# A change to a kernel

A Trainium2 kernel in raw Bass. Each change is traced through the code before it is run; then its result is given, and at the end why.

## The inputs

From the reference program:

~~~python
D_MODEL = 1024
BATCH = 1
SEQ = 2048
DEPTH = 2
DEC_BATCH = 8
DEC_SEQ = 1
PAST_LEN = 2048
PAGE_SIZE = 128
D_MIX = D_MODEL
A_HEADS = 8
A_KV_HEADS = 2
A_HEAD_DIM = 64
A_GROUP = A_HEADS // A_KV_HEADS
A_WIDTH = A_HEADS * A_HEAD_DIM
KV_WIDTH = A_KV_HEADS * A_HEAD_DIM
WINDOW = 128
BLOCK = 128
ROPE_THETA = 10000.0
B_WIDTH = D_MIX // 4
B_HEAD_DIM = 64
B_HEADS = B_WIDTH // B_HEAD_DIM
DECAY_LORA = 32
AAA_LORA = 32
B_SHIFT = 3 * B_WIDTH + DECAY_LORA + AAA_LORA
LNX_EPS = 1e-5 * 8 ** 2
C_WIDTH = D_MIX - A_WIDTH - B_WIDTH
C_BLOCKS = 4
C_BLOCK_DIM = C_WIDTH // C_BLOCKS
CONV_W = 4
LRU_C = 8.0
EPS = 1e-6
IN_SIZES = (A_WIDTH, KV_WIDTH, KV_WIDTH, A_WIDTH, B_SHIFT, B_WIDTH, C_WIDTH, C_WIDTH)
P_IN = sum(IN_SIZES)
IN_OFFSETS = tuple(int(o) for o in np.cumsum(IN_SIZES)[:-1])
B_OFFSETS = (B_WIDTH, 2 * B_WIDTH, 3 * B_WIDTH, 3 * B_WIDTH + DECAY_LORA)
kernel_name = "hymba_swa_rwkv7_rglru_step"
~~~

The reference program's inputs, by name, type and shape:

~~~text
x_prompt: float32 [1, 2048, 1024]
x_sample: float32 [8, 1, 1024]
c_prompt: float32 [1, 1024]
c_sample: float32 [8, 1024]
cache_swa_k: float32 [2, 8, 128, 2, 64]
cache_swa_v: float32 [2, 8, 128, 2, 64]
state_rwkv_shift: float32 [2, 8, 832]
state_rwkv_wkv: float32 [2, 8, 4, 64, 64]
state_lru_conv: float32 [2, 8, 3, 256]
state_lru_h: float32 [2, 8, 256]
norm_pre: float32 [2, 1024]
norm_post: float32 [2, 1024]
w_mod: float32 [2, 1024, 3072]
b_mod: float32 [2, 3072]
w_in: float32 [2, 1024, 2880]
w_out: float32 [2, 1024, 1024]
attn_sinks: float32 [2, 8]
rwkv_mu: float32 [2, 832]
rwkv_w0: float32 [2, 256]
rwkv_w_up: float32 [2, 32, 256]
rwkv_a0: float32 [2, 256]
rwkv_a_up: float32 [2, 32, 256]
rwkv_k_k: float32 [2, 256]
rwkv_k_a: float32 [2, 256]
rwkv_r_k: float32 [2, 4, 64]
rwkv_lnx_w: float32 [2, 256]
rwkv_lnx_b: float32 [2, 256]
lru_conv_w: float32 [2, 4, 256]
lru_conv_b: float32 [2, 256]
lru_gate_a_w: float32 [2, 4, 64, 64]
lru_gate_a_b: float32 [2, 256]
lru_gate_x_w: float32 [2, 4, 64, 64]
lru_gate_x_b: float32 [2, 256]
lru_lambda: float32 [2, 256]
~~~

## The kernel

This version passes the check below. Parts that the changes do not touch are left out, as marked.

~~~python
from contextlib import ExitStack
import numpy as np
import concourse.bass as bass
from concourse import mybir
ALU = mybir.AluOpType
ACT = mybir.ActivationFunctionType
F32 = mybir.dt.float32
BF16 = mybir.dt.bfloat16
AX_X = mybir.AxisListType.X
P = 128
D = 1024
KC = D // P
SEQ = 2048
NT = SEQ // P
DEPTH = 2
# ... lines 16 to 24 left out
LORA = 32
# ... lines 26 to 30 left out
ROOT_D = float(D) ** 0.5
LRU_C = 8.0
DECAY = float(np.exp(-0.5))
NEG = -1e30
PIN = 2880
C_R, C_K, C_V, C_WA, C_KA, C_Q, C_XC, C_VA, C_GB, C_GC, C_GA = (
# ... lines 37 to 42 left out
NPRM = sum(n for _, n in PRM.values())
# ... lines 44 to 53 left out
def BEFORE(n):
    return n + 1
def STEP(n, k, per):
    return n * per + (per + k)
class Link:
# ... lines 59 to 66 left out
    def end(self):
        assert self.k == self.per, (self.sem, self.k, self.per)
def over(ap, axis, count):
    v = ap.unsqueeze(axis)
    shape = list(v.shape)
    shape[axis] = count
    return v.to_broadcast(shape)
TILE_SEMS = """x_squared x_root xn_ready xT_lo xT_hi hT_lo hT_hi
 rk_mm wka_mm wka_out waT_mm v_mm rk_out pB_ready q_mm q_out xs_ready carried tw_ready lora_mm vbT_mm vst_ready
 sq_ready kksum_mm sgw_ready a_ready cum_ready exps_ready bonus_in bd_ready bonus_mm bonus_out
 gA_mm gB_mm gC_mm ntn_ready q_init g_ready gC_ready btT_mm bt_out
 xv_mm xv_out conv_ready lru_mm gates_ready lru_exps lru_t lru_root yC_ready kknorm
 gbc_mm gbc_out ga_mm ga_copied ga_out
 rope_ready qT_mm qT_ready kT_ready
 s0_mm s1_mm neg0 neg1 es0 es1 exp0 exp1 den0 den1 pn0 pn1 pT0_mm pT1_mm pT0_act pT0_dve pT1_act pT1_dve pv0_mm pv_mm yA_ready window_moved
 y_mm y_sums y_root yn_ready ynT_mm yB_ready ytm_ready
 s_mm o0_mm o1_mm o_squared o_root o_ready""".split()
TILE_STEPS = {"inv_mm": 5, "inv_act": 5, "inv_dve": 5, "q_mm5": 5, "q_dve": 5, "rh_ready": 2, "rh_mm": 2, "u_mm": 2,
              "u_act": 2, "s_ready": 2, "sp_ready": 2}
ACT_SEMS = """kknorm lru_root hT_lo x_squared rk_out wka_out pB_ready q_out xv_out tw_ready sgw_ready a_ready
 exps_ready gbc_out inv_act bt_out gates_ready lru_exps qT_ready kT_ready ga_copied ga_out es0 es1 exp0 exp1
 u_act pT0_act pT1_act o_squared hT_hi""".split()
PE_SEMS = [k for k in TILE_SEMS + list(TILE_STEPS) if k.endswith("_mm") or k in ("xT_lo", "xT_hi", "q_mm5")]
POOL_SEMS = "x_root y_root o_root pn0 pn1 sp_ready".split()
DVE_SEMS = [k for k in TILE_SEMS + list(TILE_STEPS) if k not in PE_SEMS + ACT_SEMS + POOL_SEMS]
PE_STEPS = """ssq_mm proj_mm perm_mm lora_mm kk_mm lru_mm bonus_mm sa_mm vb_mm sr_mm s_mm mean_mm var_mm pt_mm pv_mm o_mm
 ossq_mm""".split()
ACT_STEPS = """root silu tw sig w kknorm gates lru_exps lru_root exp yroot oroot""".split()
DVE_STEPS = """sq ms h proj xs u kksq bonus_in skk vdiag bonus qrows s_new sr y neg ysq lru_t var pd h_new pt ys osq oms""".split()
SAMPLE_SEMS = ("pe", "act", "dve", "x_s", "in_small", "kv_in", "stored")
def AT(step, l):
    steps = next(x for x in (PE_STEPS, ACT_STEPS, DVE_STEPS) if step in x)
    return l * len(steps) + steps.index(step) + 1
DCHUNKS = [(128 * j, 128) for j in range(6)] + [(C_WA, 64), (C_KA, 128)] + [(C_Q + 128 * j, 128) for j in range(4)] + \
    [(C_XC, 128), (C_XC + 128, 128), (C_VA, 128), (C_GB, 128), (C_GB + 128, 128), (C_GC, 128), (C_GC + 128, 128)] + \
    [(C_GA + 128 * j, 128) for j in range(4)]
DGROUPS = ((C_R, 512, (0, 1, 2, 3)), (C_V, 448, (4, 5, 6, 7)), (C_Q, 512, (8, 9, 10, 11)), (C_XC, 384, (12, 13, 14)),
# ... lines 104 to 109 stand in the diff
POOL_T = 3
DVE_T, DVE_L, DVE_D = 22, 14, 50
def program(nc, d):
    with ExitStack() as ctx:
# ... lines 114 to 117 left out
        Win = sb("w_in", [P, KC, PIN])
        Wout = sb("w_out", [P, KC, D])
        prm = sb("prm", [P, NPRM])
        cst = sb("cst", [P, NCST])
        lora = sb("lora", [2 * LORA, 4 * P])
        gatew = sb("gatew", [P, 4, P])
        mod = sb("mod", [P, 24, 1 + B])
        gs = sb("gs", [P, KC, 1 + B])
        gpc = sb("gpc", [P, KC, 1 + B])
        gp = sb("gp", [P, D])
# ... lines 128 to 132 left out
        xa = sb("xa", [P, D])
        hT = sb("hT", [P, 2, KC, P])
# ... lines 135 to 144 left out
        RB = sb("RB", [P, 1024])
        small = sb("small", [P, 64])
# ... lines 147 to 163 left out
        Sp = sb("sp", [P, 2, PAIRS, HD])
# ... lines 165 to 168 left out
        xsT = sb("xsT", [P, KC, B])
# ... lines 170 to 185 left out
        Pm = RA[:, :].rearrange("p (j s k) -> p j s k", j=2, k=256)
        PT = RB[:, :].rearrange("p (f s q) -> p f s q", f=2, q=P)
        rot = RB[:, 0:640]
        s = {k: sem("s_" + k) for k in TILE_SEMS + list(TILE_STEPS)}
        smp = {k: sem("d_" + k) for k in SAMPLE_SEMS}
        L = {k: sem("l_" + k) for k in (
            "const", "prm", "win", "wout", "wmod0", "wmod1", "wmod2", "wmod3", "wmod4", "wmod5", "mod_mm", "modT_mm", "row_mm", "row_out", "silu_c", "mod_out", "gpc", "gp_mm",
            "gp_out", "sp1", "sp2", "sp3", "cleared", "settled", "padded", "cast", "state", "x_in", "rope_in", "xr_in", "y_out",
            "dve_t", "dve_w", "dve_x", "pool_t", "pool_x", "pool_w", "act_t", "dve_l", "act_l", "zeros", "layer_end", "dve_d")}
        at = [0]
        def view(n, *shape):
            v = RA[:, at[0]:at[0] + n]
            at[0] += n
            if len(shape) == 2:
                v = v.rearrange("p (a b) -> p a b", b=shape[1])
# ... lines 201 to 236 left out
        wmod = [v.rearrange("p (k c) -> p k c", c=P) for v in (
            RA[:, 0:1024], RA[:, 1024:2048], W1[:, :, :].rearrange("p a b -> p (a b)"),
            W2[:, :, :].rearrange("p a b -> p (a b)"), xr, RB[:, :])]
        wmod_in = [L["wmod%d" % b] for b in range(NWM)]
        def par(name, rows=P):
            o, n = PRM[name]
            return prm[0:rows, o:o + n]
# ... lines 244 to 246 left out
        ident = con("ident")
        ones = con("ones")
        rowbuf = [hT[:, 0, 4 * b:4 * b + 4, :].rearrange("p k t -> p (k t)") for b in range(2)]
        PS = {k: ctx.enter_context(nc.psum_tensor(k, [P, 512], F32))
              for k in ("G0", "G1", "M0", "M1", "M2", "M3", "M4", "M5")}
        G0, G1, M0, M1, M2, M3, M4, M5 = PS["G0"], PS["G1"], PS["M0"], PS["M1"], PS["M2"], PS["M3"], PS["M4"], PS["M5"]
# ... lines 253 to 255 left out
        def _(sp):
            sp.sem_inc(L["y_out"], 16)
            sp.sem_inc(L["state"], 16)
# ... lines 259 to 265 stand in the diff
                def rows(x, i):
                    return x[bass.ds(i * P, P), :]
                def load_x(i):
                    sp.dma_start(xa[:, :], rows(src, i)).then_inc(L["x_in"], 16)
                def load_rope(i, n):
                    sp.wait_ge(s["rope_ready"], BEFORE(n))
                    sp.dma_start(rope[:, :], d["rope"][i]).then_inc(L["rope_in"], 16)
                def residual_and_store(i, n):
# ... lines 274 to 276 left out
                    sp.dma_start(rows(dst, i), ob).then_inc(L["y_out"], 16)
                sp.wait_ge(L["layer_end"], l + 1)
# ... lines 279 to 286 stand in the diff
                with sp.Fori(0, NT - 2) as i:
                    n = l * NT + i
# ... lines 289 to 298 left out
                sp.wait_ge(L["y_out"], (l + 1) * NT * 16 + 16)
                for buf, x in ((dcst, d["dcst"]), (dshift, d["shift_s"][l]), (dconv, d["conv_s"][l]), (dh0, d["h_s"][l])):
                    sp.dma_start(buf, x).then_inc(smp["in_small"], 16)
                for k in range(4):
# ... lines 303 to 308 stand in the diff
                sp.dma_start(d["vo_s"][l], pj[:, 14, :]).then_inc(smp["stored"], 16)
                sp.dma_start(d["shifto_s"][l], pj[:, 0:7, :]).then_inc(smp["stored"], 16)
                sp.dma_start(d["convo_s"][l], dcnew).then_inc(smp["stored"], 16)
                sp.wait_ge(smp["dve"], AT("s_new", l))
                sp.dma_start(d["wkvo_s"][l], dS).then_inc(smp["stored"], 16)
# ... lines 314 to 321 stand in the diff
            sp.dma_start(d["y_s"], xsT[:, :, :]).then_inc(smp["x_s"], 16)
            sp.wait_ge(smp["x_s"], 32)
            sp.wait_ge(L["state"], DEPTH * 96 + 16)
            sp.wait_ge(smp["stored"], DEPTH * 96)
            sp.wait_ge(L["y_out"], DEPTH * NT * 16 + 16)
        @block.tensor
        def _(pe):
# ... lines 329 to 337 left out
            def channels(out, H, col, width):
                for k in range(KC):
                    last = mm(out[0:width, :], Win[:, k, col:col + width], H[:, k, :], start=k == 0, stop=k == KC - 1)
                return last
            def column_groups(out, lhs, rhs):
                for k in range(KC):
# ... lines 344 to 350 stand in the diff
                        last = mm(out[0:width, column:column + rows], rowbuf[group % 2][:, start:start + width],
                                  fold[:, 0:rows], start=True, stop=True)
                    return last
                def mod_channels(g):
                    return to_channels(g, g, M0, 1 + B, [(P * j, P, 9 * (4 * g + j)) for j in range(4)])
                pe.wait_ge(L["padded"], l + 1)
                pe.wait_ge(L["const"], 48)
                pe.wait_ge(L["layer_end"], l + 1)
                for q in range(24):
                    pe.wait_ge(wmod_in[q % NWM], (l * (24 // NWM) + (q // NWM + 1)) * 16)
                    g, j = q // 4, q % 4
                    column_groups((G0, G1)[g % 2][:, P * j:P * j + P], cpad, lambda k: wmod[q % NWM][:, k, :])\
                        .then_inc(L["mod_mm"], 1)
# ... lines 364 to 376 stand in the diff
                        last = T(G0[:, P * k:P * k + P], xa[:, P * k:P * k + P])
                    last.then_inc(s["xT_lo"], 1)
# ... lines 379 to 383 left out
                def fill_rk(m, H):
                    pe.wait_ge(s["hT_hi"], DONE(m))
                    pe.wait_ge(s["gbc_out"], BEFORE(m))
# ... lines 387 to 389 left out
                def fill_wka(m, H):
                    pe.wait_ge(s["pT1_act"], BEFORE(m))
                    fill(M0, H, C_WA, 192, range(KC)).then_inc(s["wka_mm"], 1)
                def fill_v(m, H):
                    pe.wait_ge(s["yA_ready"], BEFORE(m))
                    channels(G1[:, 0:P], H, C_V, P)
                    pe.wait_ge(s["wka_out"], DONE(m))
                    pe.wait_ge(s["pT1_dve"], BEFORE(m))
                    pe.sem_inc(L["settled"], 1)
                    T(M1[0:64, 256:256 + P], wab[:, :]).then_inc(s["waT_mm"], 1)
                    channels(G1[:, P:2 * P], H, C_V + P, P).then_inc(s["v_mm"], 1)
                def front(m):
                    pe.wait_ge(s["xs_ready"], DONE(m))
                    pe.wait_ge(s["pT1_dve"], BEFORE(m))
                    T(M1[:, 0:P], xs[:, 4, :])
                    T(M1[:, P:2 * P], xs[:, 5, :]).then_inc(s["vbT_mm"], 1)
                    pe.wait_ge(s["tw_ready"], DONE(m))
                    pe.wait_ge(s["pT1_act"], BEFORE(m))
# ... lines 408 to 414 left out
                    pe.wait_ge(s["ytm_ready"], BEFORE(m))
                    mm(M2[:, 0:256], ones, tmp, start=True, stop=True).then_inc(s["kksum_mm"], 1)
                def tile(n, b, ahead, next2):
# ... lines 418 to 421 left out
                    fill(G1[:, 2 * P:3 * P], H, C_VA, P, range(KC)).then_inc(s["xv_mm"], 1)
# ... lines 423 to 429 left out
                    fill(G0, H, C_Q, 512, range(6, KC)).then_inc(s["q_mm"], 1)
                    pe.wait_ge(s["bonus_in"], DONE(n))
                    pe.wait_ge(s["xv_out"], DONE(n))
                    mm(G1[:, 0:256], ones, bonv[:, :], start=True, stop=True).then_inc(s["bonus_mm"], 1)
# ... lines 434 to 443 left out
                    pe.wait_ge(s["gates_ready"], DONE(n))
                    pe.wait_ge(s["o_ready"], BEFORE(n))
# ... lines 446 to 572 left out
                    pe.wait_ge(L["zeros"], l + 1)
                    pe.wait_ge(s["inv_act"], STEP(n, 5, 5))
                    pe.wait_ge(s["inv_dve"], STEP(n, 5, 5))
                    scores(1, M0, M1).then_inc(s["s1_mm"], 1)
# ... lines 577 to 585 left out
                    pe.wait_ge(s["pn0"], DONE(n))
                    probs(0, M3, M4).then_inc(s["pT0_mm"], 1)
# ... lines 588 to 591 left out
                    pe.wait_ge(s["pn1"], DONE(n))
                    probs(1, M0, M1).then_inc(s["pT1_mm"], 1)
                    next_state(1)
                    outputs(1).then_inc(s["y_mm"], 1)
                    pe.wait_ge(s["pT0_act"], DONE(n))
                    pe.wait_ge(s["pT0_dve"], DONE(n))
                    pe.wait_ge(s["ga_copied"], DONE(n))
                    values(0).then_inc(s["pv0_mm"], 1)
                    gates(3).then_inc(s["gbc_mm"], 1)
                    pe.wait_ge(s["pT1_act"], DONE(n))
                    pe.wait_ge(s["pT1_dve"], DONE(n))
                    values(1).then_inc(s["pv_mm"], 1)
# ... lines 604 to 615 left out
                    pe.wait_ge(s["yA_ready"], DONE(n))
                    pe.wait_ge(s["yB_ready"], DONE(n))
                    def project(h, o):
                        for k in range(KC):
# ... lines 620 to 637 stand in the diff
                tile(l * NT + NT - 2, 0, True, False)
                tile(l * NT + NT - 1, 1, False, False)
                one = con("reset")[:, 1:2].to_broadcast([P, P])
                pe.wait_ge(s["o1_mm"], BEFORE((l + 1) * NT))
# ... lines 642 to 649 left out
                for g, (col, width, _) in enumerate(DGROUPS):
                    column_groups((G0, G1)[g % 2][:, 0:width], dhp, lambda k: Win[:, k, col:col + width])\
                        .then_inc(L["row_mm"], 1)
# ... lines 653 to 662 left out
                mm(M2[:, 0:16], ones, dq1[:, :], start=True, stop=True).then_inc(smp["pe"], 1)
# ... lines 664 to 687 left out
                mm(M0[:, 0:16], ones, dyv[:, :], start=True, stop=True).then_inc(smp["pe"], 1)
                pe.wait_ge(smp["dve"], AT("ysq", l))
                mm(M0[:, 16:32], ones, dq1[:, :], start=True, stop=True).then_inc(smp["pe"], 1)
# ... lines 691 to 701 left out
                for h in range(2):
                    column_groups((G0, G1)[h], ysp, lambda k: Wout[:, k, 512 * h:512 * h + 512])\
                        .then_inc(L["row_mm"], 1)
# ... lines 705 to 708 left out
                for k in range(KC):
                    last = mm(M4[:, 0:B], one, dsq[:, k, :], start=k == 0, stop=k == KC - 1)
                last.then_inc(smp["pe"], 1)
        @block.scalar
        def _(act):
            for name in ACT_SEMS:
# ... lines 715 to 748 stand in the diff
                        last = A(H[:, k, :], G0[:, P * k:P * k + P], ACT.Identity, bias=mod[:, k, 0:1],
                                 scale=gs[:, k, 0:1])
                    last.then_inc(s["hT_lo"], 1)
# ... lines 752 to 757 left out
                def copy_rk(m):
                    act.wait_ge(s["rk_mm"], DONE(m))
                    act.wait_ge(s["carried"], BEFORE(m))
                    A(pB[:, 0:4, 1:P + 1], G0[:, :].rearrange("p (c t) -> p c t", c=4), ACT.Copy).then_inc(s["rk_out"], 1)
                def copy_wka(m):
                    act.wait_ge(s["wka_mm"], DONE(m))
                    A(qk[:, 512:640], M0[:, 64:192], ACT.Copy)
                    A(wab[:, :], M0[:, 0:64], ACT.Copy).then_inc(s["wka_out"], 1)
                def copy_v(m):
# ... lines 767 to 769 left out
                    A(pB[:, 4:6, 1:P + 1], G1[:, 0:256].rearrange("p (c t) -> p c t", c=2), ACT.Copy).then_inc(s["pB_ready"], 1)
# ... lines 771 to 774 left out
                def decays(m):
                    act.wait_ge(s["lora_mm"], DONE(m))
                    act.wait_ge(s["y_mm"], BEFORE(m))
                    act.wait_ge(s["ynT_mm"], BEFORE(m))
# ... lines 779 to 786 left out
                    A(kkv, M2[:, 0:256], ACT.Sqrt).then_inc(s["kknorm"], 1)
# ... lines 788 to 790 left out
                    A(Ex, cx, ACT.Exp, scale=-DECAY).then_inc(s["exps_ready"], 1)
                def tile(n, b, ahead, next2):
                    act.wait_ge(s["xv_mm"], DONE(n))
                    act.wait_ge(s["conv_ready"], BEFORE(n))
                    A(xcb[:, :, 3:P + 3], G1[:, 0:256].rearrange("p (c t) -> p c t", c=2), ACT.Copy)
                    act.wait_ge(s["window_moved"], BEFORE(n))
                    A(Vt[:, 1, :], G1[:, 256:384], ACT.Copy).then_inc(s["xv_out"], 1)
# ... lines 798 to 801 left out
                    last.then_inc(s["gates_ready"], 1)
                    act.wait_ge(s["gates_ready"], DONE(n))
                    act.wait_ge(s["q_mm"], DONE(n))
                    A(qk[:, 0:512], G0[:, :], ACT.Copy).then_inc(s["q_out"], 1)
                    def power(level):
# ... lines 807 to 812 left out
                        A(NW[half[0], w:], M0[half[0], 256 * w:512].rearrange("p (w u c) -> p w u c", u=U, c=CH),
                          ACT.Copy).then_inc(s["inv_act"], 1)
# ... lines 815 to 821 left out
                    last.then_inc(s["bt_out"], 1)
                    power(2)
                    act.wait_ge(L["y_out"], n * 16 + 16)
# ... lines 825 to 830 left out
                    A(la2, laa, ACT.Square).then_inc(s["lru_exps"], 1)
                    power(3)
                    act.wait_ge(s["qT_mm"], DONE(n))
                    A(kT[:, P:2 * P], M3[:, 0:P], ACT.Copy).then_inc(s["kT_ready"], 1)
                    A(qT[:, :, :], M4[:, :].rearrange("p (c t) -> p c t", c=4), ACT.Copy).then_inc(s["qT_ready"], 1)
# ... lines 836 to 838 left out
                    if ahead:
                        h_lo(n + 1, hT[:, 1 - b])
                    act.wait_ge(s["ga_mm"], DONE(n))
                    A(stB[:, :], G1[:, :], ACT.Copy).then_inc(s["ga_copied"], 1)
                    power(5)
                    if ahead:
                        h_hi(n + 1, hT[:, 1 - b])
                    def exps(j, neg, es, done):
                        act.wait_ge(neg, DONE(n))
                        A(small[:, 40 + 4 * j:44 + 4 * j], small[:, 32 + 4 * j:36 + 4 * j], ACT.Exp).then_inc(es, 1)
                        for k in range(4):
                            last = A(Pm[:, j, k, :], Pm[:, j, k, :], ACT.Exp,
                                     bias=small[:, 16 + 4 * j + k:17 + 4 * j + k], scale=SCALE,
                                     accum_out=small[:, 24 + 4 * j + k:25 + 4 * j + k])
                        last.then_inc(done, 1)
                    def solved(m):
                        act.wait_ge(s["u_mm"], STEP(n, m + 1, 2))
                        for r, o in zip(half, HB):
                            last = A(Ub[r], o[r, 0:P].rearrange("p (a b) -> p a b", a=2), ACT.Copy)
                        last.then_inc(s["u_act"], 1)
                    exps(0, s["neg0"], s["es0"], s["exp0"])
                    solved(0)
                    exps(1, s["neg1"], s["es1"], s["exp1"])
                    act.wait_ge(s["pT0_mm"], DONE(n))
                    A(PT[:, 0, :, :], M3[:, :].rearrange("p (k q) -> p k q", k=4), ACT.Copy).then_inc(s["pT0_act"], 1)
                    solved(1)
                    act.wait_ge(s["pT1_mm"], DONE(n))
                    act.wait_ge(s["pv0_mm"], DONE(n))
                    A(PT[:, 0, :, :], M0[:, :].rearrange("p (k q) -> p k q", k=4), ACT.Copy).then_inc(s["pT1_act"], 1)
                    act.wait_ge(s["ga_copied"], DONE(n))
                    A(stB[:, :], stB[:, :], ACT.Silu).then_inc(s["ga_out"], 1)
                    act.wait_ge(s["gbc_mm"], DONE(n))
                    act.wait_ge(s["o1_mm"], BEFORE(n))
# ... lines 872 to 878 stand in the diff
                        copy_wka(n + 1)
                        copy_v(n + 1)
                        low_rank(n + 1)
                    act.wait_ge(s["o0_mm"], DONE(n))
                    A(RB[:, 0:512], M5[:, :], ACT.Square, accum_out=small[:, 3:4])
                    if ahead:
# ... lines 885 to 896 stand in the diff
                tile(l * NT + NT - 2, 0, True, False)
                tile(l * NT + NT - 1, 1, False, False)
# ... lines 899 to 911 left out
                A(dw[:, :, :], dw[:, :, :], ACT.Exp, scale=-DECAY).then_inc(smp["act"], 1)
                act.wait_ge(smp["pe"], AT("kk_mm", l))
                A(dkk[:, :], M2[:, 0:16], ACT.Sqrt).then_inc(smp["act"], 1)
# ... lines 915 to 926 left out
                act.wait_ge(smp["dve"], AT("neg", l))
                A(dm[0:64, 5:6], dm[0:64, 3:4], ACT.Exp)
                A(Pd[0:64, :], M4[0:64, 0:P + 1], ACT.Exp, bias=dm[0:64, 2:3], scale=SCALE,
                  accum_out=dm[0:64, 4:5]).then_inc(smp["act"], 1)
# ... lines 931 to 935 left out
        def _(pool):
            for name in POOL_SEMS:
                pool.sem_inc(s[name], TILE_STEPS.get(name, 1))
            tt, ts = nc.gpsimd.tensor_tensor, nc.gpsimd.tensor_scalar
            link = Link(pool, L["pool_t"], POOL_T)
            xlink = Link(pool, L["pool_x"], 1)
# ... lines 942 to 948 stand in the diff
                    pool.sem_inc(L["pool_w"], 1)
                    xlink(ts(small[:, 1:2], small[:, 0:1], D * EPS, None, ALU.add))
                    tt(small[:, 7:8], small[:, 1:2], minus, ALU.pow).then_inc(s["x_root"], 1)
                    xlink.end()
                def tile(n, next2):
# ... lines 954 to 958 left out
                    pool.wait_ge(s["exps_ready"], DONE(n))
                    pool.wait_ge(s["s_ready"], STEP(n, 0, 2))
                    decayed(0)
                    pool.wait_ge(s["den0"], DONE(n))
                    tt(Pm[:, 0], Pm[:, 0], over(small[:, 24:28], 2, 256), ALU.mult).then_inc(s["pn0"], 1)
                    pool.wait_ge(s["s_ready"], STEP(n, 1, 2))
                    decayed(1)
                    pool.wait_ge(s["den1"], DONE(n))
                    tt(Pm[:, 1], Pm[:, 1], over(small[:, 28:32], 2, 256), ALU.mult).then_inc(s["pn1"], 1)
                    pool.wait_ge(s["y_sums"], DONE(n))
                    pool.sem_inc(L["pool_w"], 1)
                    link(ts(small[:, 56:60], small[:, 52:56], HD * LNX_EPS, None, ALU.add))
                    tt(small[:, 56:60], small[:, 56:60], minus.to_broadcast([P, 4]), ALU.pow).then_inc(s["y_root"], 1)
# ... lines 972 to 975 left out
                    pool.sem_inc(L["pool_w"], 1)
                    link(ts(small[:, 5:6], small[:, 5:6], D * EPS, None, ALU.add))
                    tt(small[:, 60:61], small[:, 5:6], minus, ALU.pow).then_inc(s["o_root"], 1)
# ... lines 979 to 986 left out
        def _(dve):
            for name in DVE_SEMS:
                dve.sem_inc(s[name], TILE_STEPS.get(name, 1))
            tt, stt, ts = nc.vector.tensor_tensor, nc.vector.scalar_tensor_tensor, nc.vector.tensor_scalar
            cp, red, rcp, ms = nc.vector.tensor_copy, nc.vector.tensor_reduce, nc.vector.reciprocal, nc.vector.memset
            dve.wait_ge(L["const"], 48)
# ... lines 993 to 998 left out
            ms(xs[:, :, :], 0.0).then_inc(L["cleared"], 1)
            dve.wait_ge(L["cleared"], 1)
            dve.wait_ge(L["cast"], 2)
            link = Link(dve, L["dve_t"], DVE_T)
            front = Link(dve, L["dve_x"], DVE_X)
# ... lines 1004 to 1010 stand in the diff
                cp(cpad[:, :, 0:1 + B], cT[:, :, :]).then_inc(L["padded"], 1)
                dve.wait_ge(L["state"], l * 96 + 16)
# ... lines 1013 to 1017 left out
                ms(hcar[:, :], 0.0)
                ms(flag[:, :], 1.0)
# ... lines 1020 to 1036 stand in the diff
                dve.wait_ge(L["sp2"], 2 * l + 1)
                ll(ts(spc[:, 2, :], spc[:, 1, :], 1.0, None, ALU.add))
                ll(ts(spc[:, 3, :], spc[:, 2, :], -1.0, None, ALU.add))
                ts(spc[:, 4, :], spc[:, 3, :], 0.0, None, ALU.is_equal).then_inc(L["sp3"], 1)
# ... lines 1041 to 1045 left out
                ll(tt(spc[:, 6, :], spc[:, 6, :], spc[:, 5, :], ALU.mult))
                ll(tt(spc[:, 7, :], spc[:, 4, :], spc[:, 1, :], ALU.mult))
                ll(tt(spc[:, 6, :], spc[:, 6, :], spc[:, 7, :], ALU.add))
                ll(ts(spc[:, 8, :], spc[:, 10, :], 0.0, None, ALU.max))
                ll(tt(spc[:, 8, :], spc[:, 8, :], spc[:, 6, :], ALU.add))
# ... lines 1051 to 1060 stand in the diff
                v3 = lambda t: t.rearrange("p (c t) -> p c t", c=2)
                v4 = lambda t: t.rearrange("p (u c) -> p u c", c=CH)
                def token_shift(m):
                    front.start(m)
                    dve.wait_ge(s["pB_ready"], DONE(m))
                    dve.wait_ge(s["bonus_out"], BEFORE(m))
# ... lines 1067 to 1072 left out
                    cp(pB[:, :, 0:1], pB[:, :, P:P + 1]).then_inc(s["carried"], 1)
                    dve.wait_ge(s["y_mm"], BEFORE(m))
                    front(tt(v3(kkr), xs[:, 2:4, :], over(par("kk"), 2, P), ALU.mult))
                    tt(tmp, kkr, kkr, ALU.mult).then_inc(s["sq_ready"], 1)
                def operands(m):
# ... lines 1078 to 1090 left out
                    dve.wait_ge(s["exps_ready"], DONE(m))
# ... lines 1092 to 1096 left out
                def tile(n, b, ahead, next2):
# ... lines 1098 to 1115 left out
                    cp(xcb[:, :, 0:3], xcb[:, :, P:P + 3]).then_inc(s["conv_ready"], 1)
                    dve.wait_ge(s["bonus_mm"], DONE(n))
                    tt(bonv[:, :], G1[:, 0:256], xsv, ALU.mult).then_inc(s["bonus_out"], 1)
# ... lines 1119 to 1126 left out
                    tt(Q[:, :, :], NW[:, 0], over(eye[:, :], 1, U), ALU.add).then_inc(s["q_init"], 1)
                    dve.wait_ge(s["o_ready"], BEFORE(n))
# ... lines 1129 to 1180 left out
                        dve.sem_inc(L["dve_w"], 1)
# ... lines 1182 to 1197 left out
                    dve.wait_ge(s["s0_mm"], DONE(n))
# ... lines 1199 to 1222 left out
                    dve.wait_ge(s["s1_mm"], DONE(n))
# ... lines 1224 to 1229 left out
                    dve.wait_ge(s["pT0_mm"], DONE(n))
                    cp(PT[:, 1, :, :], M4[:, :].rearrange("p (k q) -> p k q", k=4)).then_inc(s["pT0_dve"], 1)
                    rhs(1)
                    dve.wait_ge(s["pT1_mm"], DONE(n))
                    dve.wait_ge(s["pv0_mm"], DONE(n))
                    cp(PT[:, 1, :, :], M1[:, :].rearrange("p (k q) -> p k q", k=4)).then_inc(s["pT1_dve"], 1)
# ... lines 1236 to 1246 left out
                    red(small[:, 52:56], Q[:, :, :], AX_X, ALU.add).then_inc(s["y_sums"], 1)
# ... lines 1248 to 1250 left out
                    dve.wait_ge(s["pv_mm"], DONE(n))
                    dve.wait_ge(s["ga_out"], DONE(n))
                    dve.wait_ge(s["o1_mm"], BEFORE(n))
                    tt(yT[:, 0:4, :], G1[:, :].rearrange("p (c t) -> p c t", c=4),
                       stB[:, :].rearrange("p (c t) -> p c t", c=4), ALU.mult).then_inc(s["yA_ready"], 1)
                    cp(kT[:, 0:P], kT[:, P:2 * P])
                    cp(Vt[:, 0, :], Vt[:, 1, :])
                    cp(mk[:, 0:P], mkprev[:, 1, :]).then_inc(s["window_moved"], 1)
                    dve.wait_ge(s["gbc_out"], DONE(n))
# ... lines 1260 to 1278 left out
                    dve.wait_ge(s["o_root"], DONE(n))
                    stt(ob[:, 0:512], M5[:, :], small[:, 60:61], gp[:, 0:512], ALU.mult, ALU.mult)
                    link(stt(ob[:, 512:1024], M4[:, :], small[:, 60:61], gp[:, 512:1024], ALU.mult, ALU.mult))
# ... lines 1282 to 1288 stand in the diff
                with dve.Fori(0, NT // 2 - 1) as i:
                    tile(l * NT + 2 * i, 0, True, True)
# ... lines 1291 to 1293 left out
                dve.wait_ge(s["o_ready"], BEFORE((l + 1) * NT))
# ... lines 1295 to 1308 left out
                for g, (_, width, _) in enumerate(DGROUPS):
                    dve.wait_ge(L["row_mm"], l * (ROWS - MODG) + (g + 1))
                    cp(rowbuf[g % 2][:, 0:width], (G0, G1)[g % 2][:, 0:width]).then_inc(L["row_out"], 1)
                dve.wait_ge(smp["in_small"], (l + 1) * 64)
                dve.wait_ge(smp["pe"], AT("proj_mm", l))
# ... lines 1314 to 1433 left out
def _lay_out(inp):
# ... lines 1435 to 1485 left out
    ident = np.eye(P, dtype=f)
# ... lines 1487 to 1490 left out
    neg = np.full((P, P), NEG, f)
# ... lines 1492 to 1537 left out
~~~

## The check

Each version is built for the chip and then run in the instruction-level simulator with its race detector on. The run must end, and the outputs must be finite and agree with the reference within bounds. A version can fail by a data race, a semaphore race, a deadlock, NaN or inf, wrong values, a read of memory that it has not written, or a refusal by the build. The simulator fills memory that was never written with NaN and refuses most reads of bytes that still belong to an earlier tile.

## Change 1, to the kernel above

~~~diff
--- before.py
+++ after.py
@@ -104,6 +104,10 @@
            (C_GB, 512, (15, 16, 17, 18)), (C_GA, 512, (19, 20, 21, 22)))
 MODG = 3 * D // 512
 CG = 32
+WIN_PIECES = ((C_R, 512), (C_WA, 192), (C_V, 256), (C_XC, 384), (C_Q, 512), (C_GA, 512), (C_GB, 512))
+WIN_RK, WIN_WKA, WIN_V, WIN_ALL = 1, 2, 3, 7
+def WIN(l, pieces):
+    return (l * len(WIN_PIECES) + pieces) * 16
 NWM = 6
 ROWS = MODG + len(DGROUPS) + 2
 DVE_X = 11
@@ -259,7 +263,15 @@
             sp.dma_start(cst[:, :], d["cst"]).then_inc(L["const"], 16)
             sp.dma_start(cT[:, :, :], d["cT"]).then_inc(L["const"], 16)
             sp.dma_start(RB[:, 0:384], d["masks"]).then_inc(L["const"], 16)
-            sp.dma_start(xsT[:, :, :], d["x_s"]).then_inc(smp["x_s"], 16)
+            def load_w_mod(l, q):
+                if q >= NWM:
+                    sp.wait_ge(L["mod_mm"], l * 24 + (q - NWM + 1))
+                sp.dma_start(wmod[q % NWM], d["w_mod"][l, q]).then_inc(wmod_in[q % NWM], 16)
+            def load_w_in(l):
+                for col, width in WIN_PIECES:
+                    sp.dma_start(Win[:, :, col:col + width], d["w_in"][l][:, :, col:col + width]).then_inc(L["win"], 16)
+            for q in range(NWM - 1):
+                load_w_mod(0, q)
             for l in range(DEPTH):
                 src = d["x_prompt"] if l == 0 else d["x_mid"]
                 dst = d["y_prompt"] if l == DEPTH - 1 else d["x_mid"]
@@ -279,8 +291,12 @@
                 load_x(0)
                 load_rope(0, l * NT)
                 if l == 0:
-                    sp.wait_ge(L["mod_mm"], 24 - NWM + 1)
-                    sp.dma_start(Win[:, :, :], d["w_in"][0]).then_inc(L["win"], 16)
+                    sp.dma_start(xsT[:, :, :], d["x_s"]).then_inc(smp["x_s"], 16)
+                    sp.wait_ge(L["cast"], 2)
+                for q in range(NWM - 1 if l == 0 else 0, 24):
+                    load_w_mod(l, q)
+                if l == 0:
+                    load_w_in(0)
                     sp.dma_start(Wout[:, :, :], d["w_out"][0]).then_inc(L["wout"], 16)
                 sp.wait_ge(s["xT_hi"], DONE(l * NT))
                 load_x(1)
@@ -303,6 +319,9 @@
                     sp.dma_start(KTs[:, 2 * k:2 * k + 2, 0:P], d["kc"][l][:, 2 * k:2 * k + 2, :]).then_inc(smp["kv_in"], 16)
                 sp.dma_start(Vc, d["vc"][l]).then_inc(smp["kv_in"], 16)
                 sp.dma_start(dS, d["wkv_s"][l]).then_inc(smp["kv_in"], 16)
+                if l < DEPTH - 1:
+                    sp.wait_ge(smp["pe"], AT("proj_mm", l))
+                    load_w_in(l + 1)
                 sp.wait_ge(smp["dve"], AT("u", l))
                 sp.wait_ge(smp["dve"], AT("qrows", l))
                 sp.dma_start(d["ko_s"][l], drq[:, 0, :]).then_inc(smp["stored"], 16)
@@ -314,8 +333,6 @@
                 sp.wait_ge(smp["dve"], AT("h_new", l))
                 sp.dma_start(d["ho_s"][l], dh0).then_inc(smp["stored"], 16)
                 if l < DEPTH - 1:
-                    sp.wait_ge(smp["pe"], AT("proj_mm", l))
-                    sp.dma_start(Win[:, :, :], d["w_in"][l + 1]).then_inc(L["win"], 16)
                     sp.wait_ge(smp["pe"], AT("o_mm", l))
                     sp.dma_start(Wout[:, :, :], d["w_out"][l + 1]).then_inc(L["wout"], 16)
             sp.wait_ge(L["layer_end"], DEPTH + 1)
@@ -344,7 +361,7 @@
                     c = CG * (k % 4)
                     last = mm(out[c:c + CG, :], lhs[:, k, :], rhs(k), start=k < 4, stop=k >= 4)
                 return last
-            with pe.Fori(0, DEPTH) as l:
+            for l in range(DEPTH):
                 def to_channels(group, row, out, rows, chunks):
                     pe.wait_ge(L["row_out"], l * ROWS + (row + 1))
                     for start, width, column in chunks:
@@ -364,13 +381,12 @@
                     if j == 3 and g > 0:
                         mod_channels(g - 1)
                 mod_channels(MODG - 1).then_inc(L["modT_mm"], 1)
-                pe.wait_ge(L["gpc"], l + 1)
-                for k in range(KC):
-                    last = mm((M1 if k < 4 else M2)[:, P * (k % 4):P * (k % 4) + P],
-                              gpc[:, k, 0:1].to_broadcast([P, P]), ident, start=True, stop=True)
-                last.then_inc(L["gp_mm"], 1)
-                pe.wait_ge(L["gp_out"], l + 1)
-                pe.wait_ge(L["mod_out"], l + 1)
+                def post_gain():
+                    pe.wait_ge(L["gpc"], l + 1)
+                    for k in range(KC):
+                        last = mm((M1 if k < 4 else M2)[:, P * (k % 4):P * (k % 4) + P],
+                                  gpc[:, k, 0:1].to_broadcast([P, P]), ident, start=True, stop=True)
+                    last.then_inc(L["gp_mm"], 1)
                 def x_lo(m):
                     pe.wait_ge(s["xn_ready"], DONE(m))
                     for k in range(4):
@@ -620,18 +636,23 @@
                             last = mm(o[:, :], yT[:, k, :], Wout[:, k, 512 * h:512 * h + 512], start=k == 0,
                                       stop=k == KC - 1)
                         return last
+                    pe.wait_ge(L["wout"], (l + 1) * 16)
                     project(0, M5).then_inc(s["o0_mm"], 1)
                     if ahead:
                         front(n + 1)
                     project(1, M4).then_inc(s["o1_mm"], 1)
                 x_lo(l * NT)
                 x_hi(l * NT)
-                pe.wait_ge(L["win"], (l + 1) * 16)
+                pe.wait_ge(L["win"], WIN(l, WIN_RK))
                 fill_rk(l * NT, hT[:, 0])
+                post_gain()
+                pe.wait_ge(L["win"], WIN(l, WIN_WKA))
                 fill_wka(l * NT, hT[:, 0])
+                pe.wait_ge(L["gp_out"], l + 1)
+                pe.wait_ge(L["win"], WIN(l, WIN_V))
                 fill_v(l * NT, hT[:, 0])
-                pe.wait_ge(L["wout"], (l + 1) * 16)
                 front(l * NT)
+                pe.wait_ge(L["win"], WIN(l, WIN_ALL))
                 with pe.Fori(0, NT // 2 - 1) as i:
                     tile(l * NT + 2 * i, 0, True, True)
                     tile(l * NT + 2 * i + 1, 1, True, True)
@@ -715,34 +736,28 @@
                 act.sem_inc(s[name], TILE_STEPS.get(name, 1))
             A = nc.scalar.activation
             link = Link(act, L["act_t"], 1)
+            def load_small(l):
+                act.dma_start(prm[:, :], d["prm"][l]).then_inc(L["prm"], 16)
+                act.dma_start(lora[:, :], d["lora"][l]).then_inc(L["prm"], 16)
+                act.dma_start(gatew[:, :, :], d["gatew"][l]).then_inc(L["prm"], 16)
+            load_small(0)
             act.wait_ge(L["const"], 48)
             A(cT[:, :, :], cT[:, :, :], ACT.Silu).then_inc(L["silu_c"], 1)
             A(mkprev[:, :, :], RB[:, 0:256].rearrange("p (a b) -> p a b", a=2), ACT.Copy).then_inc(L["cast"], 1)
             A(mk[:, P:2 * P], RB[:, 256:384], ACT.Copy).then_inc(L["cast"], 1)
-            with act.Fori(0, DEPTH) as l:
-                act.wait_ge(s["o1_mm"], BEFORE(l * NT))
-                act.wait_ge(L["layer_end"], l + 1)
-                act.dma_start(prm[:, :], d["prm"][l]).then_inc(L["prm"], 16)
-                act.dma_start(lora[:, :], d["lora"][l]).then_inc(L["prm"], 16)
-                act.dma_start(gatew[:, :, :], d["gatew"][l]).then_inc(L["prm"], 16)
-                act.wait_ge(L["cast"], 2)
-                act.wait_ge(L["y_out"], l * NT * 16 + 16)
-                act.wait_ge(L["cleared"], 1)
-                for q in range(24):
-                    if q >= NWM:
-                        act.wait_ge(L["mod_mm"], l * 24 + (q - NWM + 1))
-                    act.dma_start(wmod[q % NWM], d["w_mod"][l, q]).then_inc(wmod_in[q % NWM], 16)
+            for l in range(DEPTH):
+                if l > 0:
+                    act.wait_ge(s["o1_mm"], BEFORE(l * NT))
+                    act.wait_ge(L["layer_end"], l + 1)
+                    load_small(l)
                 act.wait_ge(L["sp1"], l + 1)
                 A(spc[:, 1, :], spc[:, 0, :], ACT.Exp, scale=-1.0).then_inc(L["sp2"], 1)
                 act.wait_ge(L["sp1"], l + 1)
                 act.wait_ge(L["sp3"], 2 * l + 1)
                 A(spc[:, 5, :], spc[:, 2, :], ACT.Ln).then_inc(L["sp2"], 1)
-                act.wait_ge(L["mod_mm"], (l + 1) * 24)
-                act.wait_ge(L["mod_out"], l + 1)
-                act.wait_ge(L["zeros"], l + 1)
-                def x_square(m):
+                def x_square(m, junk):
                     act.wait_ge(L["x_in"], (m + 1) * 16)
-                    A(RB[:, :], xa[:, :], ACT.Square, accum_out=small[:, 0:1]).then_inc(s["x_squared"], 1)
+                    A(junk, xa[:, :], ACT.Square, accum_out=small[:, 0:1]).then_inc(s["x_squared"], 1)
                 def h_lo(m, H):
                     act.wait_ge(s["xT_lo"], DONE(m))
                     for k in range(4):
@@ -872,7 +887,7 @@
                     A(yT[:, 4:8, :], G0[:, :].rearrange("p (c t) -> p c t", c=4), ACT.Silu).then_inc(s["gbc_out"], 1)
                     if next2:
                         act.wait_ge(s["pv_mm"], DONE(n))
-                        x_square(n + 2)
+                        x_square(n + 2, RB[:, :])
                     if ahead:
                         copy_rk(n + 1)
                     if ahead:
@@ -885,12 +900,14 @@
                         decays(n + 1)
                     act.wait_ge(s["o1_mm"], DONE(n))
                     A(RB[:, 512:1024], M4[:, :], ACT.Square, accum_out=small[:, 4:5]).then_inc(s["o_squared"], 1)
-                x_square(l * NT)
+                x_square(l * NT, hT[:, 1].rearrange("p k t -> p (k t)"))
+                act.wait_ge(L["mod_out"], l + 1)
+                act.wait_ge(L["zeros"], l + 1)
                 h_lo(l * NT, hT[:, 0])
                 h_hi(l * NT, hT[:, 0])
                 for step in (copy_rk, copy_wka, copy_v, low_rank, decays):
                     step(l * NT)
-                x_square(l * NT + 1)
+                x_square(l * NT + 1, hT[:, 1].rearrange("p k t -> p (k t)"))
                 with act.Fori(0, NT // 2 - 1) as i:
                     tile(l * NT + 2 * i, 0, True, True)
                     tile(l * NT + 2 * i + 1, 1, True, True)
@@ -942,7 +959,7 @@
             minus = expo[:, 0:1]
             nc.gpsimd.memset(minus, -0.5).then_inc(L["pool_w"], 1)
             pool.wait_ge(L["pool_w"], 1)
-            with pool.Fori(0, DEPTH) as l:
+            for l in range(DEPTH):
                 def x_root(m):
                     xlink.start(m)
                     pool.wait_ge(s["x_squared"], DONE(m))
@@ -1004,7 +1021,7 @@
             ll = Link(dve, L["dve_l"], DVE_L)
             dl = Link(dve, L["dve_d"], DVE_D)
             dve.sem_inc(L["layer_end"], 1)
-            with dve.Fori(0, DEPTH) as l:
+            for l in range(DEPTH):
                 ll.start(l)
                 dve.wait_ge(L["silu_c"], 1)
                 ll(ms(cpad, 0.0))
@@ -1020,17 +1037,6 @@
                 cp(mk[:, 0:P], mkprev[:, 0, :]).then_inc(L["zeros"], 1)
                 dve.wait_ge(L["zeros"], l + 1)
                 dve.wait_ge(L["prm"], (l + 1) * 48)
-                for g in range(MODG):
-                    dve.wait_ge(L["mod_mm"], l * 24 + 4 * (g + 1))
-                    cp(rowbuf[g % 2], (G0, G1)[g % 2][:, :]).then_inc(L["row_out"], 1)
-                dve.wait_ge(L["modT_mm"], l + 1)
-                ll(tt(mod[:, :, :], M0[:, 0:216].rearrange("p (q b) -> p q b", q=24), over(par("bmod"), 2, 9), ALU.add))
-                ll(ts(gs[:, :, :], mod[:, 8:16, :], 1.0, None, ALU.add))
-                tt(gs[:, :, :], gs[:, :, :], over(par("npre"), 2, 9), ALU.mult).then_inc(L["mod_out"], 1)
-                tt(gpc[:, :, :], mod[:, 16:24, :], over(par("npost"), 2, 9), ALU.mult).then_inc(L["gpc"], 1)
-                dve.wait_ge(L["gp_mm"], l + 1)
-                ts(gp[:, 0:512], M1[:, :], ROOT_D, None, ALU.mult)
-                ts(gp[:, 512:1024], M2[:, :], ROOT_D, None, ALU.mult).then_inc(L["gp_out"], 1)
                 lam = par("lam")
                 ll(ts(spc[:, 10, :], lam, -1.0, None, ALU.mult))
                 tt(spc[:, 0, :], lam, spc[:, 10, :], ALU.max).then_inc(L["sp1"], 1)
@@ -1051,10 +1057,22 @@
                 ts(spc[:, 11, :], spc[:, 8, :], LRU_C, None, ALU.mult)
                 ts(spc[:, 9, :], spc[:, 8, :], -LRU_C, None, ALU.mult).then_inc(L["sp3"], 1)
                 dve.wait_ge(L["sp3"], 2 * l + 2)
-                ll.end()
                 def x_mean(m):
                     dve.wait_ge(s["x_root"], DONE(m))
                     ts(xa[:, :], xa[:, :], small[:, 7:8], ROOT_D, ALU.mult, ALU.mult).then_inc(s["xn_ready"], 1)
+                x_mean(l * NT)
+                for g in range(MODG):
+                    dve.wait_ge(L["mod_mm"], l * 24 + 4 * (g + 1))
+                    cp(rowbuf[g % 2], (G0, G1)[g % 2][:, :]).then_inc(L["row_out"], 1)
+                dve.wait_ge(L["modT_mm"], l + 1)
+                ll(tt(mod[:, :, :], M0[:, 0:216].rearrange("p (q b) -> p q b", q=24), over(par("bmod"), 2, 9), ALU.add))
+                ll(ts(gs[:, :, :], mod[:, 8:16, :], 1.0, None, ALU.add))
+                tt(gs[:, :, :], gs[:, :, :], over(par("npre"), 2, 9), ALU.mult).then_inc(L["mod_out"], 1)
+                tt(gpc[:, :, :], mod[:, 16:24, :], over(par("npost"), 2, 9), ALU.mult).then_inc(L["gpc"], 1)
+                dve.wait_ge(L["gp_mm"], l + 1)
+                ts(gp[:, 0:512], M1[:, :], ROOT_D, None, ALU.mult)
+                ts(gp[:, 512:1024], M2[:, :], ROOT_D, None, ALU.mult).then_inc(L["gp_out"], 1)
+                ll.end()
                 xsk = xs[:, 2:4, :].rearrange("p c t -> p (c t)")
                 xsr = xs[:, 0:2, :].rearrange("p c t -> p (c t)")
                 xsv = xs[:, 4:6, :].rearrange("p c t -> p (c t)")
@@ -1282,7 +1300,6 @@
                     dve.wait_ge(L["xr_in"], (n + 1) * 16)
                     tt(ob, ob, xr, ALU.add).then_inc(s["o_ready"], 1)
                     link.end()
-                x_mean(l * NT)
                 token_shift(l * NT)
                 operands(l * NT)
                 x_mean(l * NT + 1)
~~~

### Trace

1. The hunks in order.
 - Constants: `WIN_PIECES`, seven column ranges of `Win`, and `WIN(l, pieces)`, a threshold on `L["win"]`.
 - SP prologue: `xsT` load moved; `load_w_mod` for q = 0..4 on `wmod_in[q]`; `load_w_in` issues seven DMAs on `L["win"]`.
 - SP per layer: wait `cast` 2, remaining `w_mod` loads, then `load_w_in(0)` and `Wout`.
 - SP sample part: `load_w_in(l + 1)` moved up behind `proj_mm`.
 - PE: python loop; `post_gain` (M1, M2) moved behind `fill_rk`; waits on `win`, `gp_out` and `wout` redistributed.
 - ACT: `load_small`; `w_mod` loads removed, with their waits on `cast`, `y_out`, `cleared` and `mod_mm`; `x_square` takes a junk operand, `hT[:, 1]` at the layer head.
 - Pool: python loop.
 - DVE: python loop; the mod block moved behind softplus and behind `x_mean(l * NT)`; `ll.end()` moved down.

2. Do the pieces cover `Win`? The widths are 512 + 192 + 256 + 384 + 512 + 512 + 512 = 2880 = `PIN`. `DGROUPS` gives C_R 0..511 and C_V with 448 columns, which is V 256 plus the 192 of WA/KA. Source and destination use the same column slice. Coverage closes.

3. Which bytes does PE read after each `win` wait? `fill_rk` reads the C_R piece after `WIN(l, 1)`; `fill_wka` reads C_WA, 192 wide, after `WIN(l, 2)`; `fill_v` reads C_V and C_V + P after `WIN(l, 3)`; the tiles read the rest after `WIN(l, 7)`. For l = 0 the thresholds are 16, 32, 48 and 112; for l = 1 they are 128, 144, 160 and 224. By piece order the mapping is right.

4. What can raise `L["win"]` to 16? The body is
 `for col, width in WIN_PIECES: sp.dma_start(Win[:, :, col:col + width], ...).then_inc(L["win"], 16)`.
 No wait stands between two trips, so all seven DMAs can be in flight on one semaphore. Each has 128 partitions on both sides, so k = 16 and each DMA posts sixteen separate +1 writes. The Trainium skill (DMA: Bandwidth & Descriptors) states that engines finish independently, that only the full count means all data landed, and that when two DMAs in flight share one semaphore a wait for the first one's total can pass on the later one's early increments. With piece 0 at 15 of 16 and one engine already finished with piece 1, the count is 16. `pe.wait_ge(L["win"], WIN(0, 1))` then passes while one engine's partitions of columns C_R..C_R+511 are not written.

5. Does any other edge order piece 0 before piece 1's increments? Both are on the SP queue. The same page says that placing DMAs on one queue is not an ordering of completion; the strongly ordered increment covers earlier writes of its own SDMA engine only. PE's other waits before `fill_rk` are on `hT_hi` and `gbc_out`, which say nothing of `win`. No edge closes it. The same holds at 32 and 48. At 112 all seven are complete, so `WIN_ALL` is sound.

6. Do the shown waits of the old code already have this shape? `L["const"]` 48 waits for all three DMAs, `prm` (l + 1) * 48 for all three, and `in_small` (l + 1) * 64 for all four. The old `win` had one DMA per layer and one threshold. `w_mod` keeps one semaphore per buffer, and q is issued only after `mod_mm` has passed the former user of that buffer. The partial threshold with later increments outstanding is new here. For l = 1 the seven loads are issued in the sample part, again without a wait between them.

7. Are the early `w_mod` loads safe? q = 0..4 go to RA, W1, W2 and `xr`; q = 5 goes to RB, which holds the masks. SP waits `cast` 2 before q = 5, and ACT's reads of RB are exactly the two `cast` increments. That closes RB. The removed `cleared` wait ordered these loads behind DVE's initial memsets; lines 993 to 998 are left out, so whether one of them touches RA, W1, W2 or `xr` cannot be seen and nothing is concluded. For l = 1, SP has passed `wait_ge(L["y_out"], (l + 1) * NT * 16 + 16)` of layer 0 and `layer_end` 2 before loading.

8. Can the new junk output collide? `hT[:, 1]` is distinct from `rowbuf`, which is `hT[:, 0]`. Later writers of `hT[:, 1]` shown are ACT itself, by `h_lo(n + 1, ...)`, `h_hi(n + 1, ...)` and the second `x_square`; PE reads it only after `hT_lo`/`hT_hi`. In layer 1, ACT has waited for `o1_mm` and `layer_end` 2. The junk has 8 * 128 = 1024 columns, equal to `xa`. It closes, and RB, now possibly in use as `wmod[5]`, is no longer written by it.

9. Do the reordered engines wait in a circle? DVE's `x_mean(0)` needs `x_root`, Pool needs `x_squared`, and ACT needs `x_in` after `sp2`; DVE gives `sp1` and `sp3` before `x_mean`. PE's mod matmuls need row copies that DVE makes after `x_mean`. SP loads further `w_mod` after `mod_mm`, which PE gives for group 0 without DVE. PE `x_lo` needs `xn_ready`, already given. `h_lo` needs `mod_out`, given before DVE waits for `gp_mm`. PE reaches `post_gain` after `fill_rk`, which needs `hT_hi` and `win`; DVE then gives `gp_out`. `Wout` is issued behind `Win`, before SP waits for `xT_hi`. No cycle is found.

10. Are the banks free? `x_lo` writes G0 after `mod_channels` waited on all `row_out`, so DVE's G0/G1 copies are over. `fill_wka` writes M0 after `post_gain` waited for `gpc`, later on DVE than the read of M0 into `mod`; that read is also followed by linked operations. M1 and M2 hold the gain until `gp_out`, which stands before `fill_v`'s transpose into M1 and before `front`. These close.

11. Is the `ll` count kept? The same two `ll(tt/ts)` calls on `mod` and `gs` moved with their block, and `ll.end()` moved behind them. The total is unchanged against `DVE_L` = 14. The x loads are also untouched.

12. Weighing: steps 4 and 5 give a wait on `L["win"]` that increments of different outstanding DMAs can meet, at the first layer's threshold 16 and again at 32 and 48. The unordered read of `Win` is its consequence, so a semaphore race is the forecast kind. It exists in the program's ordering even where a simulated schedule finishes the pieces in turn; a detector that treats one queue's completions as ordered would let it through. The `cleared` removal remains an unseen second risk. Everything else traced closes.

Verdict before the run: it fails with a semaphore race (chance of passing: 27 in 100).

### Result

The version failed with a semaphore race.

~~~text
SemaphoreRace: PE (I-627) waits for semaphore $215 l_win >= 16, which can be met by SP (I-105) (incremented it to 16) and also by SP (I-111) (incremented it to 112): on hardware the wait may pass after either.
~~~

## Trying a fix

Steps 4 and 5 found it: I-105 is the first piece, I-111 the seventh, and the wait `l_win >= 16` is `WIN(0, 1)`. Thresholds 32 and 48 share the slip. `load_w_in` must complete each separately awaited piece before issuing the next.

~~~diff
--- before.py
+++ after.py
@@ -269,6 +269,8 @@
                 sp.dma_start(wmod[q % NWM], d["w_mod"][l, q]).then_inc(wmod_in[q % NWM], 16)
             def load_w_in(l):
-                for col, width in WIN_PIECES:
+                for piece, (col, width) in enumerate(WIN_PIECES):
                     sp.dma_start(Win[:, :, col:col + width], d["w_in"][l][:, :, col:col + width]).then_inc(L["win"], 16)
+                    if piece < WIN_V:
+                        sp.wait_ge(L["win"], WIN(l, piece + 1))
             for q in range(NWM - 1):
                 load_w_mod(0, q)
~~~

SP now waits at 16, 32 and 48 before issuing the next piece, so later increments are ordered behind those PE counts. The last four share only threshold 112. Layer 1 does the same at 128, 144 and 160. No semaphore or total changes, and each new wait needs only DMAs already issued, so no cycle arises. The removed `cleared` wait, resting on left-out memsets, remains the main risk of a hidden second fault. Chance of passing: 77 in 100.

The patched version passed the check.

The run confirms that completing the first three pieces one by one removes the race; it timed nothing and was not on a chip. The patch cures the fault with more order than needed: the first four loads no longer overlap, and SP's waits also hold back `Wout` and `load_x(1)` in layer 0 and the sample stores before layer 1. A semaphore per awaited piece would avoid that. No other printed place needs mending.

## Why change 1 failed

The rule comes from the Trainium skill (DMA: Bandwidth & Descriptors): each engine posts its own +1, so a count proves only what no other outstanding DMA can supply. An uncounted increment is safe when ordered after the wait, or after the increments that the wait counted. Before the change, one `Win` DMA per layer met one threshold, with `proj_mm` between layers. On a chip too, `fill_rk` may read partitions of `Win` not yet landed (not run).

The trace in hindsight. Steps 4 and 5 decided it and hold. Step 9 is false in one phrase: PE gives `mod_mm` "for group 0 without DVE"; PE first waits on `padded`, which DVE increments. DVE does so before `x_mean`, so no cycle follows. Step 5's list of PE's other waits before `fill_rk` is too short: `padded`, `const`, `layer_end`, the `wmod` semaphores, `row_out`, `xn_ready` and `hT_lo` are also awaited there. In layer 0 none of them follows the completion of a `Win` piece, so its conclusion stands there. Step 6 says that `w_mod` loads are issued after `mod_mm`; that wait stands only for q of 6 and more, and the first six of layer 1 rest on the `y_out` and `layer_end` waits that step 7 names. Step 12's doubt about a detector trusting one queue's order is settled by the message for the increments of these two DMAs on one semaphore: this one does not. Step 7's doubt over the removed `cleared` wait rested on left-out lines; the patched version keeps the early loads and passed, which settles nothing for a chip.

To carry over. When several DMAs share one semaphore, as when a load is split so that compute can start early, check for each wait that every increment it does not count is ordered after the wait, or after the increments that it counts. Otherwise give each separately awaited piece its own semaphore.
